# Intra-chunk score matmuls of the gated linear attention, both directions

A Trainium2 kernel in Tile, reviewed for correctness before it was run.

## The reference

~~~python
import jax, jax.numpy as jnp
from jax import lax
import numpy as np
D_MODEL = 1024
BATCH = 1
SEQ = 512
DEPTH = 1
GRID_W = 64
CTX_LEN = 256
N_HEADS = 4
D_KEY = D_MODEL // 2
D_VAL = D_MODEL
HEAD_K = D_KEY // N_HEADS
HEAD_V = D_VAL // N_HEADS
DECAY_RANK = 16
DECAY_TAU = 16.0
CHUNK = 64
D_CONV = D_MODEL
CONV_W = 3
D_FF = ((-(-8 * D_MODEL // 3)) + 255) // 256 * 256
EPS = 1e-6
IN_SPLITS = (D_KEY, D_KEY, D_VAL, D_VAL, 2 * DECAY_RANK, D_CONV, D_CONV, D_CONV, D_MODEL, D_MODEL)
N_IN = sum(IN_SPLITS)
kernel_name = "hybrid_gla_shortconv_dit_block"
def rmsnorm(x, g):
    xf = x.astype(jnp.float32)
    y = xf * lax.rsqrt(jnp.mean(xf * xf, axis=-1, keepdims=True) + EPS)
    return (y * g.astype(jnp.float32)).astype(x.dtype)
def modulate(h, shift, scale):
    return h * (1.0 + scale[:, None, :]) + shift[:, None, :]
def gla_chunked(q, k, v, log_a, s0):
    Bn, H, T, K = q.shape
    V = v.shape[-1]
    N = T // CHUNK
    f = lambda t: t.astype(jnp.float32).reshape(Bn, H, N, CHUNK, t.shape[-1])
    q, k, v, log_a = f(q), f(k), f(v), f(log_a)
    q = q * (K ** -0.5)
    b = jnp.cumsum(log_a, axis=3)
    b_mid = b[:, :, :, CHUNK // 2 - 1:CHUNK // 2, :]
    b_last = b[:, :, :, CHUNK - 1:, :]
    causal = jnp.tril(jnp.ones((CHUNK, CHUNK), dtype=bool))
    scores = jnp.einsum('bhnik,bhnjk->bhnij', q * jnp.exp(b - b_mid), k * jnp.exp(b_mid - b))
    scores = jnp.where(causal, scores, 0.0)
    o_intra = jnp.einsum('bhnij,bhnjv->bhniv', scores, v)
    kv = jnp.einsum('bhnjk,bhnjv->nbhkv', k * jnp.exp(b_last - b), v)
    decay = jnp.moveaxis(jnp.exp(b_last[:, :, :, 0, :]), 2, 0)
    def step(s, inp):
        d, kv_n = inp
        return d[..., None] * s + kv_n, s
    s_final, s_before = lax.scan(step, s0.astype(jnp.float32), (decay, kv))
    o_inter = jnp.einsum('bhnik,nbhkv->bhniv', q * jnp.exp(b), s_before)
    return (o_intra + o_inter).reshape(Bn, H, T, V), s_final
def gla_bidir(q, k, v, la_f, la_b, s0_f, s0_b):
    o_f, s_f = gla_chunked(q, k, v, la_f, s0_f)
    flip = lambda t: jnp.flip(t, axis=2)
    o_b, s_b = gla_chunked(flip(q), flip(k), flip(v), flip(la_b), s0_b)
    return o_f + flip(o_b), s_f, s_b
def project(h, w_in, w_dec_up, b_dec):
    Bn, T, _ = h.shape
    z = h @ w_in
    q, k, v, g, dd, cb, cc, ch, ga, gb = jnp.split(z, np.cumsum(IN_SPLITS)[:-1].tolist(), axis=-1)
    dd = dd.reshape(Bn, T, 2, DECAY_RANK)
    zd = jnp.einsum('btdr,drk->dbtk', dd, w_dec_up) + b_dec[:, None, None, :]
    log_a = jax.nn.log_sigmoid(zd.astype(jnp.float32)) / DECAY_TAU
    heads = lambda t, hd: t.reshape(Bn, T, N_HEADS, hd).transpose(0, 2, 1, 3)
    return (heads(q, HEAD_K), heads(k, HEAD_K), heads(v, HEAD_V), g,
            heads(log_a[0], HEAD_K), heads(log_a[1], HEAD_K), cb, cc, ch, ga, gb)
def seq_conv(u, w):
    pad = CONV_W // 2
    T = u.shape[1]
    up = jnp.pad(u, ((0, 0), (pad, pad), (0, 0)))
    y = up[:, 0:T] * w[0]
    for j in range(1, CONV_W):
        y = y + up[:, j:j + T] * w[j]
    return y
def merge_branches(o, g, cb, cc, ch, ga, gb, rows, g_head, w_gla_out, w_conv, w_conv_out, w_mix_out):
    Bn, H, T, V = o.shape
    o = rmsnorm(o, g_head).transpose(0, 2, 1, 3).reshape(Bn, T, H * V).astype(g.dtype)
    y_gla = (o * jax.nn.silu(g)) @ w_gla_out
    u = cc * ch
    if rows is None:
        uc = seq_conv(u, w_conv)
    else:
        uc = seq_conv(u.reshape(Bn * rows, T // rows, -1), w_conv).reshape(Bn, T, -1)
    y_conv = (cb * uc) @ w_conv_out
    merged = jax.nn.sigmoid(ga) * y_gla + jax.nn.sigmoid(gb) * y_conv
    return merged @ w_mix_out
def swiglu(h, w_in, w_out):
    a, b = jnp.split(h @ w_in, 2, axis=-1)
    return (jax.nn.silu(a) * b) @ w_out
def setup_inputs(seed: int = 0) -> dict:
    key = jax.random.key(seed)
    ks = jax.random.split(key, 20)
    nrm = lambda k, shape, s: jax.random.normal(k, shape, jnp.float32) * s
    return {
        "x": nrm(ks[0], (BATCH, SEQ, D_MODEL), 1.0),
        "c": nrm(ks[1], (BATCH, D_MODEL), 1.0),
        "ctx": nrm(ks[2], (BATCH, CTX_LEN, D_MODEL), 1.0),
        "c_ctx": nrm(ks[3], (D_MODEL,), 1.0),
        "w_ada": nrm(ks[4], (DEPTH, D_MODEL, 6 * D_MODEL), 0.5 * D_MODEL ** -0.5),
        "b_ada": nrm(ks[5], (DEPTH, 6 * D_MODEL), 0.01),
        "g_mix": 1.0 + nrm(ks[6], (DEPTH, D_MODEL), 0.02),
        "w_in": nrm(ks[7], (DEPTH, D_MODEL, N_IN), D_MODEL ** -0.5),
        "w_dec_up": nrm(ks[8], (DEPTH, 2, DECAY_RANK, D_KEY), DECAY_RANK ** -0.5),
        "b_dec": nrm(ks[9], (DEPTH, 2, D_KEY), 0.1),
        "g_head": 1.0 + nrm(ks[10], (DEPTH, HEAD_V), 0.02),
        "w_gla_out": nrm(ks[11], (DEPTH, D_VAL, D_MODEL), D_VAL ** -0.5),
        "w_conv": nrm(ks[12], (DEPTH, CONV_W, D_CONV), CONV_W ** -0.5),
        "w_conv_out": nrm(ks[13], (DEPTH, D_CONV, D_MODEL), D_CONV ** -0.5),
        "w_mix_out": nrm(ks[14], (DEPTH, D_MODEL, D_MODEL), D_MODEL ** -0.5),
        "g_ffn": 1.0 + nrm(ks[15], (DEPTH, D_MODEL), 0.02),
        "w_ffn_in": nrm(ks[16], (DEPTH, D_MODEL, 2 * D_FF), D_MODEL ** -0.5),
        "w_ffn_out": nrm(ks[17], (DEPTH, D_FF, D_MODEL), D_FF ** -0.5),
        "g_final": 1.0 + nrm(ks[18], (D_MODEL,), 0.02),
    }
def reference(x, c, ctx, c_ctx, w_ada, b_ada, g_mix, w_in, w_dec_up, b_dec, g_head, w_gla_out,
              w_conv, w_conv_out, w_mix_out, g_ffn, w_ffn_in, w_ffn_out, g_final):
    rows = x.shape[1] // GRID_W
    bc = ctx.shape[0]
    zeros_state = jnp.zeros((bc, N_HEADS, HEAD_K, HEAD_V), jnp.float32)
    for l in range(DEPTH):
        last = l == DEPTH - 1
        mod_lat = jnp.split(jax.nn.silu(c) @ w_ada[l] + b_ada[l], 6, axis=-1)
        mod_ctx = jnp.split(jax.nn.silu(c_ctx)[None, :] @ w_ada[l] + b_ada[l], 6, axis=-1)
        sh1, sc1, gt1, sh2, sc2, gt2 = mod_lat
        sh1c, sc1c, gt1c, sh2c, sc2c, gt2c = mod_ctx
        pl = project(modulate(rmsnorm(x, g_mix[l]), sh1, sc1), w_in[l], w_dec_up[l], b_dec[l])
        pc = project(modulate(rmsnorm(ctx, g_mix[l]), sh1c, sc1c), w_in[l], w_dec_up[l], b_dec[l])
        o_c, s_cf, s_cb = gla_bidir(pc[0], pc[1], pc[2], pc[4], pc[5], zeros_state, zeros_state)
        o_l, _, _ = gla_bidir(pl[0], pl[1], pl[2], pl[4], pl[5], s_cf, s_cb)
        mix_l = merge_branches(o_l, pl[3], pl[6], pl[7], pl[8], pl[9], pl[10], rows, g_head[l],
                               w_gla_out[l], w_conv[l], w_conv_out[l], w_mix_out[l])
        x = x + gt1[:, None, :] * mix_l
        if not last:
            mix_c = merge_branches(o_c, pc[3], pc[6], pc[7], pc[8], pc[9], pc[10], None, g_head[l],
                                   w_gla_out[l], w_conv[l], w_conv_out[l], w_mix_out[l])
            ctx = ctx + gt1c[:, None, :] * mix_c
        x = x + gt2[:, None, :] * swiglu(modulate(rmsnorm(x, g_ffn[l]), sh2, sc2), w_ffn_in[l], w_ffn_out[l])
        if not last:
            ctx = ctx + gt2c[:, None, :] * swiglu(modulate(rmsnorm(ctx, g_ffn[l]), sh2c, sc2c),
                                                  w_ffn_in[l], w_ffn_out[l])
    return rmsnorm(x, g_final)
_drawn_inputs = setup_inputs
def setup_inputs(seed=0):
    import zlib
    import numpy as np
    out = dict(_drawn_inputs(seed))
    spreads = {}
    factors = {'ctx': 14.554,
     'c_ctx': 22.611,
     'b_ada': 4.45,
     'g_mix': 6.622,
     'w_dec_up': 3.214,
     'b_dec': 64.0,
     'g_head': 176.717,
     'g_ffn': 64.0,
     'g_final': 23.818}
    for name, (base, spread) in spreads.items():
        noise = np.random.default_rng([zlib.crc32(name.encode()), seed]).standard_normal(out[name].shape)
        drawn = base * np.exp(spread * noise) if base else spread * noise
        out[name] = __import__('jax').numpy.asarray(drawn.astype(out[name].dtype))
    for name, factor in factors.items():
        out[name] = (out[name] * factor).astype(out[name].dtype)
    return out
~~~

## The kernel before

This version passed the check below.

Parts that the change does not touch are left out, as marked.

~~~python
from contextlib import ExitStack
import concourse.bass as bass
import concourse.tile as tile
from concourse import mybir
from concourse._compat import with_exitstack
from concourse.masks import make_identity
F32 = mybir.dt.float32
F32R = mybir.dt.float32r
BF16 = mybir.dt.bfloat16
U8 = mybir.dt.uint8
AF = mybir.ActivationFunctionType
ALU = mybir.AluOpType
PSUM = bass.MemoryType.PSUM
P = 128
D = 1024
KT = D // P
T = 512
TC = 256
NT = T // P
NC_ = TC // P
H = 4
HV = 256
CH = 64
DFF = 2816
FT = DFF // P
EPS = 1e-6
INV_TAU = 1.0 / 16.0
QSCALE = 128.0 ** -0.5
ORDER0 = "17 B 3 B 4 B 6 B 9 B 1 F0 5 B 1 kt0 1 A 4 F1 kv0 4 kt1 1 A 1 A 2 kv1 3 A 3 o 8 A 13 ot"
ORDER = "10 B 1 B 2 B 6 B 9 B 4 B F0 17 kt0 F1 A 2 kv0 2 kt1 11 kv1 A A 1 A A 2 o 33 ot"
ORDER3 = "3 B 4 B 3 B 12 B 4 B B 9 F1 F0 11 kt0 5 kv0 2 kt1 11 kv1 13 o 10 ot"
CQ, CK, CV, CG, CD = 0, 512, 1024, 2048, 3072
CCB, CCC, CCH, CGA, CGB = 3104, 4128, 5152, 6176, 7200
R_GM, R_GF, R_BA, R_GH, R_BD, R_WC, R_N = 0, 8, 16, 64, 66, 74, 98
@with_exitstack
def hybrid_block(ctx: ExitStack, tc: tile.TileContext, x, c, ctxt, c_ctx, w_ada, b_ada, g_mix, w_in,
# ... lines 37 to 42 left out
    cst = ctx.enter_context(tc.tile_pool(name="cst", bufs=1))
    wp = ctx.enter_context(tc.tile_pool(name="wp", bufs=3))
    up = ctx.enter_context(tc.tile_pool(name="up", bufs=1))
    sm = ctx.enter_context(tc.tile_pool(name="sm", bufs=4))
    ps = ctx.enter_context(tc.tile_pool(name="ps", bufs=8, space=PSUM))
    NU = 10
    NX = 29
    G3 = 4
    def u2(name, dt=F32, shape=(P, 512)):
        return up.tile(list(shape), dt, tag="u2", name=name, bufs=NU)
    def uv(name, dt=F32, shape=(P, 512)):
        return up.tile(list(shape), dt, tag="uv", name=name, bufs=6)
    def hbig(name):
        t = [up.tile([P, 4, T], F32R, tag="hb", name=f"{name}{i}", bufs=4) for i in range(4)]
        return t[:2], t[2:]
    def uh(name, dt=F32, shape=(P, 512)):
        return up.tile(list(shape), dt, tag="uh", name=name, bufs=8)
    def uo(name, dt=F32, shape=(P, 512)):
        return up.tile(list(shape), dt, tag="uo", name=name, bufs=8)
    def ux(name, dt=F32, shape=(P, 512)):
        return ep.tile(list(shape), dt, tag="ux", name=name, bufs=NX)
    def bank(name, shape=(P, 512)):
        return ps.tile(list(shape), F32, tag="ps", name=name, bufs=3)
    def gbank(name, shape=(P, 512)):
        return ps.tile(list(shape), F32, tag="pg", name=name, bufs=5)
# ... lines 68 to 82 left out
    def raw_unit(src, name):
        a, b = src.shape[0] // P, src.shape[1]
        r = wp.tile([P, a, b], F32, tag="raw", name=f"r_{name}", bufs=4)
        nc.sync.dma_start(r, src.rearrange("(a p) b -> p a b", p=P))
        return r
    def split_raw(r, name):
        shp = list(r.shape)
        hi = wp.tile(shp, F32R, tag="whi", name=f"h_{name}", bufs=4)
        lo = wp.tile(shp, F32R, tag="wlo", name=f"l_{name}", bufs=4)
        split(r, hi, lo)
        return hi, lo
    class Slab:
        def __init__(self, w, c0, n, name, k0=0, k1=KT):
            per = 1024 // n
            self.u = []
            for k in range(k0, k1, per):
                e = min(k + per, k1)
                hl = split_raw(raw_unit(w[k * P:e * P, c0:c0 + n], f"{name}_{k}"), f"{name}_{k}")
                self.u += [(hl, i) for i in range(e - k)]
# ... lines 102 to 105 left out
    def pe_pin(ins):
        if pinned[0]:
            tc.keep_in_program_order(ins)
    def mm(*a, **k):
        pe_pin(nc.tensor.matmul(*a, **k))
    def tr(*a):
        pe_pin(nc.tensor.transpose(*a))
    def mm3(o, a, b, start, stop):
        mm(o, a[0], b[0], start=start, stop=False)
        mm(o, a[0], b[1], start=False, stop=False)
        mm(o, a[1], b[0], start=False, stop=stop)
    def rstd_of(ss, n, width, name):
        r = sm.tile([P, n], F32, tag=f"rs{n}", name=f"rs_{name}")
# ... lines 119 to 121 left out
    hp = tc.alloc_tile_pool(name="hp", bufs=1)
    def queue_pin(ins):
        tc.keep_in_program_order(ins)
    def token_load(i):
        xt = hp.tile([P, D], F32, tag="xt", name=f"xt{i}", bufs=4)
        queue_pin(nc.sync.dma_start(xt, x[i * P:(i + 1) * P, :] if i < NT else ctxt[(i - NT) * P:(i - NT + 1) * P, :]))
        return xt
    c_rows = cst.tile([16, P], F32, name="c_rows")
# ... lines 130 to 132 left out
    ident = cst.tile([P, P], F32, name="ident")
    make_identity(nc, ident)
    vrow = u2("vrow")
    vec = cst.tile([P, R_N], F32, name="vec")
# ... lines 137 to 142 left out
    eps = cst.tile([P, 1], F32, name="eps")
    nc.vector.memset(eps, EPS)
    ones = cst.tile([P, P], F32R, name="ones")
    smask = cst.tile([P, TC + T], BF16, name="smask")
    nc.vector.memset(smask, 1.0)
    nc.vector.memset(smask.rearrange("p (n c) -> p n c", c=CH)[:, :, 0:1], 0.0)
    zeros = cst.tile([P, T], BF16, name="zeros")
    nc.vector.memset(zeros, 0.0)
    masks = []
    for d in range(2):
# ... lines 153 to 160 left out
        mk = cst.tile([P, NT, P], U8, name=f"mask{d}")
        for s_ in range(NT):
            nc.vector.tensor_copy(mk[:, s_, :], m[:, :P])
        masks.append(mk)
    TP = []
    for d in range(2):
        t = cst.tile([P, NT, P], F32, name=f"TP{d}")
# ... lines 168 to 171 left out
    c2 = cst.tile([P, 16], F32, name="c2")
    nc.scalar.activation(c2, cps[:, :16], AF.Silu)
    root = sm.tile([P, 1], F32, tag="ss", name="root")
# ... lines 175 to 179 left out
    sel = hp.tile([P, 2], F32, name="sel")
# ... lines 181 to 183 left out
    xsT = hp.tile([P, KT, T], F32, name="xsT")
    def normed(i, xt):
        junk = u2(f"junk{i}", BF16, (P, D))
        ss = sm.tile([P, 1], F32, tag="ss", name=f"ss{i}")
# ... lines 188 to 195 left out
    modT = cst.tile([P, KT, 2, 2], F32, name="modT")
    gs = cst.tile([P, KT, 2], F32, name="gs")
    def ada_load(p_):
        us = []
        src = w_ada[:, :2 * D].rearrange("(k p) (s f) -> p k s f", p=P, s=2)[:, :, :, p_ * 256:(p_ + 1) * 256]
        if p_ < 2:
            for k in range(0, KT, 2):
                if p_ == 0:
                    t = wp.tile([P, 2, 2, 256], F32, tag="raw", name=f"wa{p_}{k}", bufs=4)
                else:
                    t = hp.tile([P, 2, 2, 256], F32, tag="wa", name=f"wa{p_}{k}", bufs=4)
# ... lines 207 to 215 left out
    def ada_rows(p_, us):
        rows = gbank(f"ada{p_}")
        for k in range(KT):
            g_ = 32 * (k % 4)
            mm(rows[g_:g_ + 32, :], cw[:, k, :], us[k], start=k < 4, stop=k >= KT - 4)
        rsb = u2(f"adar{p_}")
        dve.tensor_copy(rsb, rows)
# ... lines 223 to 231 left out
    def mod_cols(p_, rsb):
        cp = gbank(f"adac{p_}")
        for i in range(4):
            mm(cp[:, 2 * i:2 * i + 2], rsb[:, i * P:(i + 1) * P], sel, start=True, stop=True)
        fs = slice(2 * p_, 2 * p_ + 2)
        ba = vec[:, R_BA:R_BA + 2 * KT].rearrange("p (s f) -> p f s", s=2)
# ... lines 238 to 256 left out
    wdu = cst.tile([P, 512], F32R, name="wdu")
    ddT = cst.tile([P, TC + T], F32R, name="ddT")
# ... lines 259 to 280 left out
    def kq_load(hd, q):
        t = wp.tile([P, 4, 256], F32, tag="raw", name=f"r_kq{hd}_{q}", bufs=4)
# ... lines 283 to 302 left out
    def v_done(hd, i, o):
# ... lines 304 to 308 left out
        if hd == 0:
            st = stv[i // 4][:, i % 4, :].rearrange("p (d m l r) -> p d m l r", d=2, m=2, l=2)
            ddr = o[:, HV:HV + 32].rearrange("p (d r) -> p d r", d=2)
            ddh = sm.tile([P, 2, 16], F32R, tag="ddh", name=f"ddh{i}", bufs=2)
# ... lines 313 to 316 left out
    def k_tile(hd, ctx_):
        if "kT" not in pr[hd]:
            pr[hd]["kT"] = gp.tile([P, TC + T], F32, tag="kT", name=f"kT{hd}", bufs=2)
# ... lines 320 to 330 left out
    def q_tile(hd):
# ... lines 332 to 334 left out
        pr[hd]["qT"] = gp.tile([P, T], F32, tag="qT", name=f"qT{hd}", bufs=2)
# ... lines 336 to 341 left out
    NW = HV + 32
    def w0_load(p_):
        r = hp.tile([P, 2, NW + 256], F32, tag="wr", name=f"r_w0{p_}", bufs=3)
# ... lines 345 to 349 left out
    def gather_v(os, src, k, passes=False, base=0):
        if passes:
            for a, b in ((0, 0), (0, 1), (1, 0)):
                for i, o in enumerate(os, base):
                    mm(o[:, :NW], src[k][a][:, i * P:(i + 1) * P], w0_at(k, 0, NW)[b],
                       start=k == 0 and a + b == 0, stop=k == KT - 1 and a == 1)
            return
        for i, o in enumerate(os, base):
            mm3(o[:, :NW], tuple(w_[:, i * P:(i + 1) * P] for w_ in src[k]), w0_at(k, 0, NW), k == 0, k == KT - 1)
    def gather(o, c0, src, k, n=T):
        mm3(o[:, :n], w0_at(k, c0, c0 + P), tuple(w_[:, :n] for w_ in src[k]), k == 0, k == KT - 1)
    w0 = []
    def warm(n):
        for _ in range(n):
            mm(vo[0], zeros[:, :P], zeros, start=True, stop=True)
    vo = [bank(f"v0_{NC_}")]
    was, wrs = [], []
    for p_ in range(4):
        if p_:
            wrs.append(w0_load(p_))
        was.append(ada_load(p_))
        if p_ == 0:
            wrs.append(w0_load(p_))
        if p_ == 1:
            xcs = [token_load(NT + i) for i in range(NC_)]
    g0raw = [raw_unit(w_in[q * 512:(q + 1) * 512, CG:CG + 256], f"g0_{q}") for q in range(2)]
    slabs = {}
    lat = (xsT[:, :4, :], xsT[:, 4:, :])
    pinned[0] = True
    normed(0, xts[0])
    for i in range(NT):
        if i + 1 < NT:
            normed(i + 1, xts[i + 1])
        turn(i, xts[i], lat, i)
    vps = bank("vps")
    tr(vps[:, :64], vrow[:64, :P], ident[:64, :64])
    dve.tensor_copy(vec[:, :64], vps[:, :64])
    rsb = ada_rows(0, was[0])
    warm(4)
    mod_cols(0, rsb)
    warm(6)
    def w0_split(p_):
        w0.append(split_raw(wrs[p_], f"w0{p_}"))
    def mod_lo(f):
        g_, sh = gs[:, f, 0:1], modT[:, f, 0, 0:1]
        src = xsT[:, f, :]
        dve.tensor_scalar(src, src, g_, sh, ALU.mult, ALU.add)
        dve.tensor_sub(h[f][1], src, f32(h[f][0]))
    w0.append(tuple(wp.tile([P, 2, NW + 256], F32R, tag=t, name=f"{t}_w00", bufs=4) for t in ("whi", "wlo")))
    act_.copy(w0[0][0], wrs[0])
    act_.activation(h[0][0], xsT[:, 0, :], AF.Identity, scale=gs[:, 0, 0:1], bias=modT[:, 0, 0, 0:1])
    dve.tensor_sub(w0[0][1], wrs[0], f32(w0[0][0]))
    mod_lo(0)
    modulate(1)
    vo += [(bank if i < 3 else gbank)(f"v0_{NC_ + i}") for i in range(1, NT)]
    ko, qo = gbank("kl0"), gbank("q0")
    def mod_ctx(f):
        t = uh(f"hc{f}", F32R, (P, 2, TC))
        mod_split(xcT[f // 4][:, f % 4, :], f, 1, t[:, 0, :], t[:, 1, :])
        hc.append((t[:, 0, :], t[:, 1, :]))
    def gather_kq(k):
        gather(ko, NW, h, k)
        gather(qo, NW + P, h, k)
    for k in range(KT):
        p_ = k // 2 + 1
        more = k % 2 == 1 and p_ < 4
        if more:
            w0_split(p_)
            gather_v(vo[:2], h, k)
            rsb = ada_rows(p_, was[p_])
            gather_kq(k - 1)
            mod_cols(p_, rsb)
            modulate(2 * p_)
            modulate(2 * p_ + 1)
            gather_v(vo[2:], h, k, base=2)
            if p_ > 1:
                for f in range(2 * p_ - 4 if p_ == 2 else 2 * p_ - 2, 2 * p_):
                    mod_ctx(f)
        else:
            gather_v(vo, h, k, passes=k == 0)
        if k % 2 or k >= 6:
            gather_kq(k)
        if k == 1:
            for i in range(NC_):
                normed(NT + i, xcs[i])
        if k == 3:
            small_vectors(((R_GH, g_head), (R_BD, b_dec[0]), (R_WC, w_conv[0])))
            wdu_ = wdu_load()
        if k == 2:
            xcT = [wp.tile([P, 4, TC], F32, tag="raw", name=f"xcT{i}", bufs=4) for i in range(2)]
            for i in range(NC_):
                turn(NT + i, xcs[i], xcT, i)
        if k == 6:
            for f in (6, 7):
                mod_ctx(f)
            wdu_split(*wdu_)
    hp.release()
    gp = tc.alloc_tile_pool(name="gp", bufs=1)
    og = []
    kT0 = pr[0]["kT"] = gp.tile([P, TC + T], F32, tag="kT", name="kT0", bufs=2)
    act_.copy(kT0[:, TC:], ko)
    pr[0]["qT"] = gp.tile([P, T], F32, tag="qT", name="qT0", bufs=2)
    dve.tensor_scalar_mul(pr[0]["qT"], qo, QSCALE)
    vc = [gbank(f"v0_{i}") for i in range(NC_)]
    kc = gbank("kc0")
    for i in range(NT):
        v_done(0, NC_ + i, vo[i])
    def head0_gather():
        for k in range(KT + 2):
            if k < KT:
                gather_v(vc, hc, k)
            if k >= 2:
                gather(kc, NW, hc, k - 2, TC)
            if k in (4, 6):
                q = k // 2 - 2
                slab_split(slabs, ("g", 0), q, g0raw[q], f"g0_{q}")
            if k == KT - 1:
                ddt(NC_, NC_ + NT)
                vps2 = gbank("vps2")
                tr(vps2[:, :R_N], vrow[:R_N, :P], ident[:R_N, :R_N])
                dve.tensor_copy(vec[:, 64:], vps2[:, 64:R_N])
    def head0_ctx():
        for i in range(NC_):
            v_done(0, i, vc[i])
        act_.copy(kT0[:, :TC], kc[:, :TC])
    def g3(name, bufs):
        return gp.tile([P, TC + T], F32, tag="g3", name=name, bufs=bufs)
    NCH, NLC, NS = (TC + T) // CH, T // CH, (TC + T) // P
    orders = [list(range(NS)), [1, 0] + list(range(NS - 1, NC_ - 1, -1))]
    def decays(hd):
        t1s, las, bs = [], [], []
        for d in range(2):
            bd = vec[:, R_BD + d * H + hd:R_BD + d * H + hd + 1]
            t1, la = g3(f"t1_{hd}{d}", G3), g3(f"la_{hd}{d}", G3)
            for (o0, n_) in ((0, TC), (TC, T)):
                z = gbank(f"z{hd}{d}{o0}")
                mm(z[:, :n_], wdu[d * 64:(d + 1) * 64, hd * P:(hd + 1) * P], ddT[d * 64:(d + 1) * 64, o0:o0 + n_],
                                 start=True, stop=True)
                act_.activation(t1[:, o0:o0 + n_], z[:, :n_], AF.Abs, bias=bd)
                dve.tensor_scalar(la[:, o0:o0 + n_], z[:, :n_], bd, 0.0, ALU.add, ALU.min)
            t1s.append(t1)
            las.append(la)
            yield
        for d in range(2):
            act_.activation(t1s[d], t1s[d], AF.Exp, scale=-1.0)
        yield
        for d in range(2):
            act_.activation(t1s[d], t1s[d], AF.Ln, bias=1.0)
            dve.tensor_sub(las[d], t1s[d], las[d])
            b = g3(f"b_{hd}{d}", G3)
            if d == 0:
                dve.tensor_tensor_scan(b, smask, las[d], 0.0, ALU.mult, ALU.add)
            else:
                dve.tensor_tensor_scan(b[:, ::-1], smask, las[d][:, ::-1], 0.0, ALU.mult, ALU.add)
            bs.append(b)
            if d == 0:
                yield
        pr[hd]["b"] = bs
    def scaled(hd):
        kT, qT = pr[hd]["kT"], pr[hd]["qT"]
        pr[hd].update(parts=[], k2s=[None, None], q2s=[None, None], decs=[None, None], kts=[None, None], states=[{}, {}])
        def first(d):
            bc = pr[hd]["b"][d].rearrange("p (n c) -> p n c", c=CH)
            mid, last = (CH // 2 - 1, CH - 1) if d == 0 else (CH // 2, 0)
            lat = bc[:, TC // CH:, :]
            X1 = gp.tile([P, NLC, CH], F32, tag="g2", name=f"X1_{hd}{d}", bufs=6)
            dve.tensor_tensor(X1, lat, lat[:, :, mid:mid + 1].broadcast_to([P, NLC, CH]), ALU.subtract)
            k2 = g3(f"k2_{hd}{d}", G3)
            dve.tensor_tensor(k2.rearrange("p (n c) -> p n c", c=CH), bc, bc[:, :, last:last + 1].broadcast_to([P, NCH, CH]), ALU.subtract)
            return bc[:, :, last], X1.rearrange("p n c -> p (n c)"), k2
        def exps1(d, X1):
            q1 = gp.tile([P, T], F32, tag="g2", name=f"q1_{hd}{d}", bufs=6)
            k1 = gp.tile([P, T], F32, tag="g2", name=f"k1_{hd}{d}", bufs=6)
            act_.activation(q1, X1, AF.Exp, scale=-INV_TAU)
            act_.activation(k1, X1, AF.Exp, scale=INV_TAU)
            return q1, k1
        def exps2(d, ends, k2):
            q2 = gp.tile([P, T], F32, tag="g2", name=f"q2_{hd}{d}", bufs=6)
            act_.activation(q2, pr[hd]["b"][d][:, TC:], AF.Exp, scale=-INV_TAU)
            act_.activation(k2, k2, AF.Exp, scale=INV_TAU)
            ed = sm.tile([P, NCH], F32, tag="ed", name=f"ed{hd}{d}")
            act_.activation(ed, ends, AF.Exp, scale=-INV_TAU)
            return q2, ed
        e0, X0, k20 = first(0)
        q10, k10 = exps1(0, X0)
        yield
        e1, X1, k21 = first(1)
        q20, ed0 = exps2(0, e0, k20)
        yield
        dve.tensor_mul(q10, q10, qT)
        dve.tensor_mul(k10, k10, kT[:, TC:])
        q11, k11 = exps1(1, X1)
        yield
        dve.tensor_mul(q20, q20, qT)
        dve.tensor_mul(k20, k20, kT)
        pr[hd]["parts"].append((q10, k10, q20, k20, ed0, 0, 1))
        q21, ed1 = exps2(1, e1, k21)
        yield
        dve.tensor_mul(q11, q11, qT)
        dve.tensor_mul(k11, k11, kT[:, TC:])
        yield
        dve.tensor_mul(q21, q21, qT)
        dve.tensor_mul(k21, k21, kT)
        pr[hd]["parts"].append((q11, k11, q21, k21, ed1, 1, 0))
    def scores(hd, d):
        q1, k1, q2, k2, ed, first_half, second_half = pr[hd]["parts"][d]
        F = gbank(f"F{hd}{d}", (P, NT, P))
        mm(F.rearrange("p s c -> p (s c)"), zeros[:, :P], zeros, start=True, stop=True)
        HC = CH // 2
        for s_ in range(NT):
            for c_ in range(2):
                for hf in range(2):
                    ko = c_ * CH + hf * HC
                    q0, q1_ = (c_ * CH, (c_ + 1) * CH) if hf == first_half else (ko, ko + HC)
                    mm(F[ko:ko + HC, s_, q0:q1_], k1[:, s_ * P + ko:s_ * P + ko + HC],
                                     q1[:, s_ * P + q0:s_ * P + q1_], start=True, stop=True)
            ko, qo = first_half * CH, second_half * CH
            mm(F[ko:ko + CH, s_, qo:qo + CH], k2[:, TC + s_ * P + ko:TC + s_ * P + ko + CH],
                             q2[:, s_ * P + qo:s_ * P + qo + CH], start=True, stop=True)
        dve.copy_predicated(TP[d], masks[d], F)
        ed2 = ed.rearrange("p (s a) -> p s a", a=2)
        q2p = q2.rearrange("p (s a c) -> p s a c", a=2, c=CH)
        k2p = k2.rearrange("p (s a c) -> p s a c", a=2, c=CH)
        dve.tensor_tensor(q2p[:, :, second_half, :], q2p[:, :, second_half, :],
                                ed2[:, NC_:, first_half:first_half + 1].broadcast_to([P, NT, CH]), ALU.mult)
        dve.tensor_tensor(k2p[:, :, first_half, :], k2p[:, :, first_half, :],
                                ed2[:, :, second_half:second_half + 1].broadcast_to([P, NS, CH]), ALU.mult)
        dec = sm.tile([P, NS], F32, tag="dec", name=f"dec{hd}{d}")
        dve.tensor_tensor(dec, ed2[:, :, 0], ed2[:, :, 1], ALU.mult)
        pr[hd]["q2s"][d] = q2
        pr[hd]["k2s"][d] = k2
        pr[hd]["decs"][d] = dec
    def keys(hd, d):
        kt = gp.tile([P, NS - 1, P], F32R, tag="kt", name=f"kt{hd}{d}", bufs=2)
        parts = []
        for a, e in ((0, 2), (2, NS - 1)):
            tp = gbank(f"kt{hd}{d}{a}", (P, 4, P))
            for i in range(a, e):
                s_ = orders[d][i]
                tr(tp[:, i - a, :], pr[hd]["k2s"][d][:, s_ * P:(s_ + 1) * P], ident)
            kl = u2(f"ktl{hd}{d}{a}", F32R, (P, e - a, P))
            split(tp[:, :e - a, :], kt[:, a:e, :], kl)
            parts += [(kt[:, a + i, :], kl[:, i, :]) for i in range(e - a)]
        pr[hd]["kts"][d] = parts
    def recur(hd, d):
        v, kts, decs, states = (pr[hd][n] for n in ("v", "kts", "decs", "states"))
        S = None
        if d == 1:
            pf = gp.tile([P, T], F32, tag="g2", name=f"pf{hd}", bufs=6)
            dve.tensor_add(pf, TP[0].rearrange("p s c -> p (s c)"), TP[1].rearrange("p s c -> p (s c)"))
            pr[hd]["pf"] = [gp.tile([P, T], F32R, tag="g2", name=f"pf{i}{hd}", bufs=6) for i in "hl"]
            split(pf, *pr[hd]["pf"])
        kv = [gbank(f"kv{hd}{d}{i}", (P, 2, HV)) for i in range(3)]
        for i, s_ in enumerate(orders[d][:-1]):
            mm3(kv[i // 2][:, i % 2, :], kts[d][i], v[s_], True, True)
        for i, s_ in enumerate(orders[d][:-1]):
            Sn = gp.tile([P, HV], F32, tag="S", name=f"S{hd}{d}{s_}", bufs=9)
            if S is None:
                dve.tensor_copy(Sn, kv[i // 2][:, i % 2, :])
            else:
                dve.scalar_tensor_tensor(Sn, S, decs[d][:, s_:s_ + 1], kv[i // 2][:, i % 2, :], ALU.mult, ALU.add)
            S = Sn
            states[d][orders[d][i + 1]] = S
    def outputs(hd):
        v, q2s, states = (pr[hd][n] for n in ("v", "q2s", "states"))
        pf = pr[hd]["pf"]
        ss = sm.tile([P, NT], F32, tag="sso", name=f"sso{hd}")
        ops = []
        for s_ in range(NT):
            sl = slice(s_ * P, (s_ + 1) * P)
            if s_ % 2 == 0:
                ob = gbank(f"o{hd}{s_}", (P, 2, HV))
            o = ob[:, s_ % 2, :]
            mm3(o, tuple(w_[:, sl] for w_ in pf), v[NC_ + s_], True, False)
            for d in range(2):
                mm(o, q2s[d][:, sl], states[d][NC_ + s_], start=False, stop=d == 1)
            ops.append(o)
        for s_ in range(NT):
            junk = gp.tile([P, HV], F32, tag="junk", name=f"ju{hd}{s_}")
            act_.activation(junk, ops[s_], AF.Square, accum_out=ss[:, s_:s_ + 1])
        pr[hd]["o"] = ops, rstd_of(ss, NT, HV, f"o{hd}")
    def turned(hd):
        ops, r = pr[hd]["o"]
        ot = [gbank(f"ot{hd}{j}") for j in range(2)]
        for s_ in range(NT):
            on = gp.tile([P, HV], F32, tag="on", name=f"on{hd}{s_}", bufs=2)
            act_.mul(on, ops[s_], r[:, s_:s_ + 1])
            for j in range(2):
                tr(ot[j][:, s_ * P:(s_ + 1) * P], on[:, j * P:(j + 1) * P], ident)
        for j in range(2):
            t = uo(f"og{hd}{j}")
            dve.tensor_scalar_mul(t, ot[j], vec[:, R_GH + j:R_GH + j + 1])
            og.append(t)
    mg = [None] * KT
    def g_tile(hd, j):
        o = bank(f"g{hd}_{j}")
        yield
        yield from proj_steps(slabs["g", hd], j, o)
        t = gp.tile([P, T], F32, tag="sg", name=f"sg{hd}_{j}", bufs=3)
        if hd == 0:
            dve.tensor_copy(t, o)
            g_open.append((j, t))
            return
        for i, t_ in g_open:
            act_.activation(t_, t_, AF.Silu)
            dve.tensor_mul(og[i], og[i], t_)
        g_open.clear()
        act_.activation(t, o, AF.Silu)
        dve.tensor_mul(og[2 * hd + j], og[2 * hd + j], t)
    g_open = []
    def gb_tile(p_, j):
        o = bank(f"gb{p_}{j}")
        yield
        yield from proj_steps(slabs["gb", p_], j, o)
        mg[2 * p_ + j] = uh(f"m{p_}{j}")
        act_.activation(mg[2 * p_ + j], o, AF.Sigmoid)
    G_ORDER = [("g", 1), ("g", 2), ("gb", 0), ("gb", 1), ("gb", 2), ("g", 3), ("gb", 3)]
    queue = [("g", 0, q) for q in range(2)] + [(a, n_, q) for n_ in range(1, H) for a in ("v", "kq") for q in range(2)] + [(a, n_, q) for a, n_ in G_ORDER for q in range(2)]
    loaded = list(g0raw)
    def load_unit():
        if len(loaded) < len(queue):
            a, n_, q = queue[len(loaded)]
            if a == "v":
                r = v_load(n_, q)
            elif a == "kq":
                r = kq_load(n_, q)
            else:
                c0 = (CG if a == "g" else CGB) + n_ * 256
                r = raw_unit(w_in[q * 512:(q + 1) * 512, c0:c0 + 256], f"{a}{n_}_{q}")
            loaded.append(r)
    splits = [2]
    def split_unit():
        i = splits[0]
        splits[0] += 1
        a, n_, q = queue[i]
        if a == "v":
            v_split(n_, q, loaded[i])
        elif a == "kq":
            kq_split(n_, q, loaded[i])
        else:
            slab_split(slabs, (a, n_), q, loaded[i], f"{a}{n_}_{q}")
        load_unit()
    def fills(hd):
        if hd < 0:
            for j in range(2):
                yield from g_tile(0, j)
        elif hd + 1 < H:
            n_ = hd + 1
            for i in range(NC_ + NT):
                yield from v_tile(n_, i)
            for t in (k_tile(n_, True), k_tile(n_, False), q_tile(n_)):
                yield from t
        else:
            for a, p_ in G_ORDER:
                for j in range(2):
                    yield from (g_tile if a == "g" else gb_tile)(p_, j)
    for _ in range(2):
        load_unit()
    stages = {hd: dict(A=decays(hd), B=scaled(hd)) for hd in range(H)}
    head0_gather()
    load_unit()
    load_unit()
    head0_ctx()
    SPLITS0 = (5, 9)
    SPLITS = (3, 34, 60, 61)
    SPLITS1 = (25, 34, 60, 61)
    SPLITS3 = (8, 15, 24, 29, 42, 46, 48, 58, 71, 76, 79, 96)
    work, nwork = fills(-1), 0
    def fill(n, hd):
        nonlocal nwork
        for _ in range(n):
            if nwork in (SPLITS0 if hd < 0 else SPLITS1 if hd == 0 else SPLITS if hd + 1 < H else SPLITS3):
                split_unit()
            next(work, None)
            nwork += 1
    fill(4, -1)
    ddt(0, NC_)
    for _ in range(2):
        next(stages[0]["A"])
    fill(5, -1)
    next(stages[0]["A"])
    fill(8, -1)
    run(stages[0]["A"])
    for hd in range(H):
        work, nwork = fills(hd), 0
        for p_ in ((ORDER0 if hd == 0 else ORDER) if hd + 1 < H else ORDER3).split():
            if p_ == "A":
                if hd + 1 < H:
                    next(stages[hd + 1]["A"], None)
            elif p_ == "B":
                next(stages[hd]["B"], None)
            elif p_ in ("ot", "o"):
                (turned if p_ == "ot" else outputs)(hd)
            elif p_[0] in "Fk":
                dict(F=scores, kt=keys, kv=recur)[p_[:-1]](hd, int(p_[-1]))
            else:
                fill(int(p_), hd)
        if hd + 1 < H:
            run(stages[hd + 1]["A"])
            fill(73 - nwork, hd)
    fill(113 - nwork, H - 1)
    pinned[0] = False
    gp.release()
    ep = ctx.enter_context(tc.tile_pool(name="ep", bufs=1))
    mod2 = cst.tile([P, KT], F32, name="mod2")
    gates = {}
    ada_todo = [(2, q) for q in range(4)] + [(3, q) for q in range(4)] + [(4, q) for q in range(4)] + [(5, q) for q in range(4)]
    ada_open = []
    def ada_tick():
        for m, q, acc in ada_open:
            o = gbank(f"ad{m}{q}")
            if m != 3:
                for i in range(2):
                    nc.tensor.matmul(o[:, :256], ones, acc[:, i, :], start=i == 0, stop=i == 1)
                g_ = gates[m][q // 2][:, (q % 2) * 256:(q % 2 + 1) * 256]
                nc.vector.tensor_add(g_, g_, o[:, :256])
            else:
                for j in range(2):
                    nc.tensor.matmul(o[:, 2 * j:2 * j + 2], acc[:, j * P:(j + 1) * P], f32(ones)[:, 0:2], start=True, stop=True)
                c_ = 2 * q
                nc.vector.tensor_tensor(mod2[:, c_:c_ + 2], o[:, 0:4].rearrange("p (f s) -> p f s", s=2)[:, :, 0],
                                        vec[:, R_BA + 24 + c_:R_BA + 24 + c_ + 2], ALU.add)
        ada_open.clear()
        if not ada_todo:
# ... lines 774 to 794 left out
    ROWS, GW = T // CH, 64
# ... lines 796 to 873 left out
    sso = cst.tile([P, NT, 2], F32, name="ssm")
# ... lines 875 to 877 left out
    def scale2(t):
        ss = sm.tile([P, 1], F32, tag="ss", name=f"s2_{t}")
# ... lines 880 to 927 left out
    def steps_of(t):
# ... lines 929 to 941 left out
        return {1: a1, 3: a3, 5: a5}
    pinned[0] = True
    gains = {}
    for t in range(NT):
# ... lines 946 to 984 left out
    sso = cst.tile([P, NT, 3], F32, name="ssf")
    KL = 14
    for ch in range(2):
# ... lines 988 to 995 left out
        for t in range(NT):
# ... lines 997 to 1004 left out
            else:
                ss = sm.tile([P, 1], F32, tag="ss", name=f"sf{t}")
# ... lines 1007 to 1014 left out
_INS = ["x", "c", "ctx", "c_ctx", "w_ada", "b_ada", "g_mix", "w_in", "w_dec_up", "b_dec", "g_head", "w_gla_out",
        "w_conv", "w_conv_out", "w_mix_out", "g_ffn", "w_ffn_in", "w_ffn_out", "g_final"]
_OUTS = [((1, 512, 1024), "float32")]
def kernel(**inputs):
# ... lines 1019 to 1025 left out
    for name in _INS:
        a = _np.ascontiguousarray(inputs[name])
        arrays[f"in_{name}_dram"] = a
        args.append(nc.dram_tensor(f"in_{name}_dram", a.shape, _mybir.dt.from_np(a.dtype), kind="ExternalInput").ap())
    for i, (shape, dtype) in enumerate(_OUTS):
        dt = _mybir.dt.from_np(_np.dtype(dtype))
        args.append(nc.dram_tensor(f"out_{i}_dram", shape, dt, kind="ExternalOutput").ap())
# ... lines 1033 to 1037 left out
~~~

## The change

The change simplifies how `scores` fills the score bank `F` for each pair of 64-token chunks. One 128x128 matmul per pair replaces four half-chunk matmuls, and the matmul that zeroed the bank first is removed because every element is now written directly. The cross-chunk block is still overwritten by the `k2`/`q2` product, and the triangular mask in `copy_predicated` still selects only the causal entries. TensorE issues fewer and fuller instructions.

~~~diff
--- before.py
+++ after.py
@@ -553,17 +553,10 @@
         pr[hd]["parts"].append((q11, k11, q21, k21, ed1, 1, 0))
     def scores(hd, d):
         q1, k1, q2, k2, ed, first_half, second_half = pr[hd]["parts"][d]
         F = gbank(f"F{hd}{d}", (P, NT, P))
-        mm(F.rearrange("p s c -> p (s c)"), zeros[:, :P], zeros, start=True, stop=True)
-        HC = CH // 2
         for s_ in range(NT):
-            for c_ in range(2):
-                for hf in range(2):
-                    ko = c_ * CH + hf * HC
-                    q0, q1_ = (c_ * CH, (c_ + 1) * CH) if hf == first_half else (ko, ko + HC)
-                    mm(F[ko:ko + HC, s_, q0:q1_], k1[:, s_ * P + ko:s_ * P + ko + HC],
-                                     q1[:, s_ * P + q0:s_ * P + q1_], start=True, stop=True)
+            mm(F[:, s_, :], k1[:, s_ * P:(s_ + 1) * P], q1[:, s_ * P:(s_ + 1) * P], start=True, stop=True)
             ko, qo = first_half * CH, second_half * CH
             mm(F[ko:ko + CH, s_, qo:qo + CH], k2[:, TC + s_ * P + ko:TC + s_ * P + ko + CH],
                              q2[:, s_ * P + qo:s_ * P + qo + CH], start=True, stop=True)
         dve.copy_predicated(TP[d], masks[d], F)
~~~

## The check

The check is the build for the chip, then a run in the instruction-level simulator with its race detector on. The run must end, and the outputs must be finite and agree with the reference within bounds. The ways it can end:

A. it passes
B. a data race: two accesses to the same memory (SBUF, PSUM or DRAM) that nothing orders, a PSUM bank conflict among them
C. a semaphore race: a wait that different increments can meet, or an increment or clear that is not ordered with a wait and can change what the wait sees
D. deadlock or hang: instructions wait on each other for ever, whether the build finds the cycle, the simulator stops, or the run times out
E. NaN or inf turns up in an output or on the way
F. wrong values: finite, but they differ from the reference by more than the check allows
G. a read of memory that was never written or still holds another tile's data, or an access out of bounds
H. the build refuses the kernel: no space, an operand or instruction that the hardware rules do not allow, or a check of the builder such as low-precision accumulation
I. the chip stops the program with an error

## The review, before the run

**Coverage of `F`.** `F` is `(P, NT, P)` in fp32, 512 columns, so one bank. For each of the four `s_`, `mm(F[:, s_, :], ...)` writes 128 partitions by 128 columns. All 512 columns are written before `copy_predicated` reads them, so dropping the zero matmul leaves no unwritten bytes.

**Written-bits.** Each matmul has `start=True, stop=True`. A later `start` clears bits over its bank and quadrants but keeps the data, as the Trainium skill's PSUM page states. Nothing accumulates in `F`, so clearing bits under earlier blocks does no harm. The `k2`/`q2` matmul overwrites its 64x64 block after the wide one. TensorE writes land in issue order, and `pe_pin` holds program order.

**Shapes and build.** Both operands are `[128, 128]` F32 slices starting at partition 0, with 128 output columns. The half-chunk output offsets at 32 and 96 are gone. `zeros` is still used in `warm`. Nothing here should be refused.

**Slots and order.** `F` keeps its tag, size and place in the `pg` rotation. Its only reader is `copy_predicated`, which Tile orders after the matmuls. `fill` and `split_unit` counts are untouched. No new race, semaphore or deadlock path appears.

**Selected values.** The causal diagonal blocks use the same `k1`/`q1` products as before. The causal cross-chunk block is replaced by `k2`/`q2`. The remainder should be masked, because the old half-size diagonal blocks already needed a triangular mask. The mask construction is partly omitted, but a 128x128 triangle fits `mk[:, s_, :]`. The copied values should match the old ones.

**Range, the doubtful place.** `b` is the running sum of softplus(-z), so it grows along the chunk in direction 0. The code forms `q1 = q*exp(-(b-b_mid)/16)` and `k1 = k*exp((b-b_mid)/16)`. An early query and a late key both carry large positive exponents. Their product is about q·k·exp((b_63-b_0)/16), spanning 63 steps. The old branch `if hf == first_half else (ko, ko + HC)` never computed that quarter, so no product spanned more than about 32 positive steps. The new matmul computes it, and also both cross-chunk corners.

Now the numbers for the drawn inputs:
- `g_mix` is about 6.6 and modulation adds about 4%, so the latent `dd` has a spread near 6.9.
- `w_dec_up` scaled by 3.214 gives z a spread near 22. It varies by about 18% between channels.
- `b_dec` has a spread of 6.4. Over 1024 channel-direction pairs the lowest is near -20, and about ten lie below -15.
- For bias -20 and spread 22, the mean softplus is about 22 per step. Over 63 steps divided by 16 that is about 87.
- The fluctuation of a 63-step mean is about 2.4, worth about 9 in the exponent. There are eight chunks per channel, plus the cross-chunk corner combinations.

fp32 overflows at exp(88.7), and q·k with `QSCALE` adds about 1 to the exponent. Some channels should therefore reach exponents of 90 to 105. Non-causal entries of `F` become inf. Each factor alone stays near exp(45) to exp(60), so `q1` and `k1` are finite and the overflow first appears in the matmul output. The old 32-step limit stays safely below 88.

`copy_predicated(TP[d], masks[d], F)` would probably not copy those entries, so the final output could still be correct. However, the inf is written to PSUM and read as an operand, and a check for finite values on the way stops there. The reference also masks such scores, so a comparison of outputs alone would pass.

The least trusted place is `mm(F[:, s_, :], k1[:, s_ * P:(s_ + 1) * P], q1[:, s_ * P:(s_ + 1) * P], start=True, stop=True)`.

A 0.20, B 0.01, C 0.005, D 0.01, E 0.72, F 0.03, G 0.01, H 0.01, I 0.005.

Forecast: E

## The result

The version produced NaN or inf.

~~~text
NonfiniteError: F00_1109 has 311 nonfinite elements, 0.47454833984375%
~~~

## Why

**What the message names.** `F00` is the bank from `gbank(f"F{hd}{d}", (P, NT, P))` with head 0 and direction 0. It holds 128 x 4 x 128 = 65536 elements, and 311/65536 is the printed 0.47454833984375%.

**The line at fault.** It is `mm(F[:, s_, :], k1[:, s_ * P:(s_ + 1) * P], q1[:, s_ * P:(s_ + 1) * P], start=True, stop=True)`. It forms key-query products that the previous loop left out.

**The arithmetic.** In direction 0, `b` is a running sum of non-negative terms that starts again in each 64-token chunk. `first` subtracts the value at index 31, and `exps1` takes `q1` with `scale=-INV_TAU` and `k1` with `scale=INV_TAU`. Within one chunk, a score term for key j and query i carries exp((b_j - b_i)/16).

The old loop took `(q0, q1_)` as the whole chunk only when `hf == first_half`, which is 0 for direction 0:
- Keys 0 to 31 met queries 0 to 63. The growing terms have i < j, so they span at most 31 steps.
- Keys 32 to 63 met queries 32 to 63, again at most 31 steps.

Keys 32 to 63 against queries 0 to 31 were never formed. The new matmul forms them, and key 63 with query 0 spans 63 steps. It also forms both cross-chunk corners. There the key's distance after its own midpoint (up to 32 steps) adds to the query's distance before its own (up to 31).

The fp32 limit is about exp(88.7). By the review's estimate, strong channels lose about 22 per step. That gives 63 x 22/16, about 87, before the fluctuation of `z` and the factors q and k are added. Over 31 steps it is about 43.

**Why the fault must lie in the added products.** The version before passed with the same `q1`, `k1`, `q2` and `k2`, so these are finite. Its half-block products and its `k2`/`q2` block were finite too. The wide matmuls write all 512 columns on all 128 partitions, so `copy_predicated` does not meet unwritten bytes. What remains is the omitted quarter of each diagonal block and the cross-chunk corners. Leaving out the corner that `k2`/`q2` overwrites, these hold 8 x 1024 + 4 x 4096 = 24576 elements. If the count was taken after that overwrite, 311 is about 1.3% of them, which fits late keys against early queries.

**Repair.** No repaired version is shown. The smallest one the evidence supports is to take out the wide `mm(F[:, s_, :], ...)` and put the removed lines back in its place: the zeroing `mm(F.rearrange("p s c -> p (s c)"), zeros[:, :P], zeros, start=True, stop=True)`, `HC`, and the `c_`/`hf` loop. As a repair it is not run, but that text is the earlier version, which passed. The loop is what prevents the overflow, since it never forms the long products. The zeroing line does not prevent overflow. It is needed with the loop because the loop leaves parts of `F` unwritten and `copy_predicated` reads all of it. This cures the overflow for these inputs. It sets no fixed bound on a 31-step exponent.

The `k2`/`q2` overwrite, the slots and the matmul order have nothing to do with the fault.

**Not settled.** The message does not say whether a matmul's write or the read by `copy_predicated` was checked, nor whether the elements are inf or NaN. The lines that build the masks are partly left out, so nothing shown proves that the bad elements would have been kept out of `TP`.

## On a chip

By the code's arithmetic the same products exceed the fp32 range on a chip, but nothing shown says that a chip stops for a non-finite value in PSUM. If `masks[d]` excludes those entries, `copy_predicated` would leave them behind and only the checker objects; if not, they reach `TP` and, through `pf`, the output. The mask lines are partly left out, so the code shown does not decide it.

## The review in hindsight

The review was right in letter and in cause. The deciding step was to read `if hf == first_half else (ko, ko + HC)` as a limit on the exponent, not as saved work, and then to put the drawn spreads of `g_mix`, `w_dec_up` and `b_dec` through the running sum against 88.7. Its statement that "the overflow first appears in the matmul output" agrees with the tile named, `F00`.

One inference was weak: "The remainder should be masked, because the old half-size diagonal blocks already needed a triangular mask". Those blocks show only that the mask cuts a triangle inside each computed diagonal block. The omitted quarter and the unused corner were zero before, so a mask that admitted them would also have passed. The forecast did not depend on this.

## What to carry to other kernels

When a change merges small matmuls into one larger matmul, list the products that are new, even those that a mask later discards. If the operands carry exp(+s) and exp(-s) of a running sum, compute the largest exponent over the new index pairs and compare it with about 88.7 for fp32. A partial block structure may be the bound that keeps the products finite. Masking after the product does not keep a non-finite value out of the intermediate tile, and the check here stopped on that tile.
